# A change to a kernel

A Trainium2 kernel in Tile. Each change is traced through the code before it is run; then its result is given, and at the end why.

## The inputs

From the reference program:

~~~python
D_MODEL = 1024
BATCH = 1
SEQ = 512
DEPTH = 1
HEAD_DIM = 64
DIFF_HEADS = 4
DIFF_QK = 2 * HEAD_DIM
DIFF_V = 2 * HEAD_DIM
DIFF_WIDTH = DIFF_HEADS * DIFF_V
SWA_Q_HEADS = 8
SWA_KV_HEADS = 2
SWA_GROUP = SWA_Q_HEADS // SWA_KV_HEADS
SWA_WIDTH = SWA_Q_HEADS * HEAD_DIM
WINDOW = 128
BLOCK = 128
MIX_WIDTH = DIFF_WIDTH + SWA_WIDTH
N_ATT_HEADS = SWA_Q_HEADS + DIFF_HEADS
COL_DQ = DIFF_HEADS * DIFF_QK
COL_DK = DIFF_HEADS * DIFF_QK
COL_DV = DIFF_HEADS * DIFF_V
COL_SQ = SWA_Q_HEADS * HEAD_DIM
COL_SK = SWA_KV_HEADS * HEAD_DIM
COL_SV = SWA_KV_HEADS * HEAD_DIM
IN_WIDTH = COL_DQ + COL_DK + COL_DV + COL_SQ + COL_SK + COL_SV
SPLITS = (COL_DQ, COL_DQ + COL_DK, COL_DQ + COL_DK + COL_DV, COL_DQ + COL_DK + COL_DV + COL_SQ, COL_DQ + COL_DK + COL_DV + COL_SQ + COL_SK)
PEER_HEADS = 8
N_KEYS = 128
N_EXPERTS = N_KEYS * N_KEYS
PEER_QUERY = 256
PEER_HALF = PEER_QUERY // 2
PEER_TOPK = 16
PEER_CHUNK = 128
LN_EPS = 1e-5
DEEPNORM_ALPHA = (2 * DEPTH) ** 0.25
def setup_inputs(seed: int = 0) -> dict:
    key = jax.random.key(seed)
    ks = jax.random.split(key, 20)
    f32 = jnp.float32
    def nrm(k, shape, s):
        return jax.random.normal(k, shape, f32) * s
    col = jnp.arange(IN_WIDTH)
    is_v = ((col >= SPLITS[1]) & (col < SPLITS[2])) | (col >= SPLITS[4])
    col_scale = jnp.where(is_v, DEEPNORM_BETA, 1.0).astype(f32)
    L, D = DEPTH, D_MODEL
    return {
        "x": nrm(ks[0], (BATCH, SEQ, D), 1.0),
        "c": nrm(ks[1], (BATCH, D), 1.0),
        "w_ada": nrm(ks[2], (L, D, 6 * D), D ** -0.5),
        "b_ada": nrm(ks[3], (L, 6 * D), 0.01),
        "w_in": nrm(ks[4], (L, D, IN_WIDTH), D ** -0.5) * col_scale,
        "lambda_q1": nrm(ks[5], (L, HEAD_DIM), 0.1),
        "lambda_k1": nrm(ks[6], (L, HEAD_DIM), 0.1),
        "lambda_q2": nrm(ks[7], (L, HEAD_DIM), 0.1),
        "lambda_k2": nrm(ks[8], (L, HEAD_DIM), 0.1),
        "subln_g": 1.0 + nrm(ks[9], (L, DIFF_V), 0.02),
        "sinks": nrm(ks[10], (L, SWA_Q_HEADS), 0.5),
        "w_out": nrm(ks[11], (L, MIX_WIDTH, D), MIX_WIDTH ** -0.5 * DEEPNORM_BETA),
        "ln1_g": 1.0 + nrm(ks[12], (L, D), 0.02),
        "ln1_b": nrm(ks[13], (L, D), 0.02),
        "w_pq": nrm(ks[14], (L, D, PEER_HEADS * PEER_QUERY), D ** -0.5),
        "sub_keys": nrm(ks[15], (L, PEER_HEADS, 2, N_KEYS, PEER_HALF), PEER_HALF ** -0.5),
        "u_tab": nrm(ks[16], (L, N_EXPERTS, D), D ** -0.5 * DEEPNORM_BETA),
        "v_tab": nrm(ks[17], (L, N_EXPERTS, D), DEEPNORM_BETA),
        "ln2_g": 1.0 + nrm(ks[18], (L, D), 0.02),
        "ln2_b": nrm(ks[19], (L, D), 0.02),
    }
def setup_inputs(seed=0):
    import zlib
    import numpy as np
    out = dict(_drawn_inputs(seed))
    spreads = {}
    factors = {'b_ada': 4.283,
     'lambda_q1': 8.0,
     'lambda_k1': 3.389,
     'lambda_q2': 4.881,
     'lambda_k2': 6.329,
     'subln_g': 7.271,
     'sinks': 5.878,
     'ln2_g': 2.909,
     'ln2_b': 2.842}
    for name, (base, spread) in spreads.items():
        noise = np.random.default_rng([zlib.crc32(name.encode()), seed]).standard_normal(out[name].shape)
        drawn = base * np.exp(spread * noise) if base else spread * noise
        out[name] = __import__('jax').numpy.asarray(drawn.astype(out[name].dtype))
    for name, factor in factors.items():
        out[name] = (out[name] * factor).astype(out[name].dtype)
    return out
~~~

## The kernel

This version passes the check below. Parts that the changes do not touch are left out, as marked.

~~~python
import math
from contextlib import ExitStack
import numpy as np
import concourse.bass as bass
import concourse.tile as tile
from concourse import mybir
from concourse.masks import make_identity
from concourse._compat import with_exitstack
F32 = mybir.dt.float32
F32R = mybir.dt.float32r
BF = mybir.dt.bfloat16
I32 = mybir.dt.int32
U32 = mybir.dt.uint32
AF = mybir.ActivationFunctionType
OP = mybir.AluOpType
AX = mybir.AxisListType
P = 128
D = 1024
S = 512
NT = S // P
KB = D // P
H = 8
K16 = 16
NKEY = 128
DT = NT - 1
TD = DT * P
TG = 16
NTG = TD // TG
EPS = 1e-5
ALPHA = 2.0 ** 0.25
LAM0 = 0.8 - 0.6 * math.exp(-0.0)
LOWEST = -3.0e38
NB = 32
GB = 8
NS = 80
GRATE = 0.54
HU = 64
T0U = P + HU
TU = S - T0U
LAST = 6
GBUF = 5
RA = 1.6
RB = 1.9
RV = 1.45
@with_exitstack
def layer(ctx: ExitStack, tc: tile.TileContext, A, out, dbg=None):
    nc = tc.nc
    dma = nc.sync.dma_start
    dbg = dbg or {}
    const = ctx.enter_context(tc.tile_pool(name="const", bufs=1))
    stream = ctx.enter_context(tc.tile_pool(name="stream", bufs=1))
    hpool = ctx.enter_context(tc.tile_pool(name="hpool", bufs=1))
    dram = ctx.enter_context(tc.tile_pool(name="dram", bufs=1, space=bass.MemoryType.DRAM))
    ident = const.tile([P, P], F32, name="ident")
    make_identity(nc, ident)
    iota = const.tile([P, P], F32, name="iota")
    mhalf = const.tile([P, 1], F32, name="mhalf")
    nc.vector.memset(mhalf, -0.5)
    modc = const.tile([P, 48], F32, name="modc")
    bada = const.tile([P, 48], F32, name="bada")
    x1_d = [dram.tile([P, D], F32, name=f"x1_d{t}") for t in range(NT)]
    h2_d = [dram.tile([P, D], F32, name=f"h2_d{t}") for t in range(2)]
    g2_d = dram.tile([1, D], F32, name="g2_d")
    a_d = [dram.tile([P, TU], F32, name=f"a_d{e}") for e in range(NS)]
    g_d = dram.tile([NTG, P, NKEY, TG], F32, name="g_d")
    pace = [None]
    def paced(ins):
        if pace[0] is not None:
            tc.add_manual_dep(ins.ins, pace[0].ins.name,
                              mybir.DependencyInfo(mybir.DependencyClass.NoSync, mybir.DependencyReason.DATA),
                              reason="spread over the blocks")
    def split(src, shape, eng_hi=None):
        hi = stream.tile(shape, F32R, name="hi", tag="hi", bufs=3)
        lo = stream.tile(shape, F32R, name="lo", tag="lo", bufs=3)
        nc.scalar.copy(hi, src)
        split.last = nc.vector.tensor_sub(lo, src, hi.bitcast(F32))
        return hi, lo
    def load_raw(src, shape):
        raw = stream.tile(shape, F32, name="raw", tag="raw", bufs=3)
        dma(raw, src)
        return raw
    def mm3(ps, lh, ll, rh, rl, first, last):
        nc.tensor.matmul(ps, lh, rh, start=first, stop=False)
        nc.tensor.matmul(ps, lh, rl, start=False, stop=False)
        nc.tensor.matmul(ps, ll, rh, start=False, stop=last)
    def rsqrt_eps(pool, src, n, scale=1.0):
        v = pool.tile([P, n], F32, name="rs_v", tag="rs_v", bufs=4)
        nc.vector.tensor_scalar(v, src, scale, EPS, op0=OP.mult, op1=OP.add)
        r = pool.tile([P, n], F32, name="rs_r", tag="rs_r", bufs=4)
        nc.gpsimd.tensor_tensor(r, v, mhalf.to_broadcast([P, n]), op=OP.pow)
        return r
    def normalize(pool, pre, half):
        st = pool.tile([P, 2, 6], F32, name="ln_st", tag="ln_st", bufs=2)
        for i in range(2):
            half(slice(i * 512, (i + 1) * 512), i)
            nc.vector.bn_stats(st[:, i, :], pre[:, i * 512:(i + 1) * 512])
        mv = pool.tile([P, 2], F32, name="ln_mv", tag="ln_mv", bufs=2)
        nc.vector.bn_aggr(mv, st)
        r = rsqrt_eps(pool, mv[:, 1:2], 1)
        nc.vector.tensor_scalar(pre, pre, mv[:, 0:1], r, op0=OP.subtract, op1=OP.mult)
    hh = hpool.tile([P, KB, S], F32R, name="hh", tag="hh")
    hl = hpool.tile([P, KB, S], F32R, name="hl", tag="hl")
    pro = ExitStack()
    psA = pro.enter_context(tc.tile_pool(name="psA", bufs=8, space=bass.MemoryType.PSUM))
    def bank(shape=None):
        t = psA.tile([P, 512], F32, name="bank", tag="bank", bufs=8)
        return t
    def row_of(pool, cols, name):
        row = pool.tile([P, D], F32, name=name, tag=name)
        for g in range(2):
            ps = bank()
            for i in range(4):
                k = g * 4 + i
                nc.tensor.matmul(ps[:, i * P:(i + 1) * P], cols[:, k:k + 1].to_broadcast([P, P]), ident,
                                 start=True, stop=True)
            nc.scalar.copy(row[:, g * 512:(g + 1) * 512], ps)
        return row
    at_stack = ExitStack()
    mixp = at_stack.enter_context(tc.tile_pool(name="mixp", bufs=1, reuse_waits="tile"))
    mh = mixp.tile([P, KB, S], F32R, name="mh")
    ml = mixp.tile([P, KB, S], F32R, name="ml")
    gp_stack = ExitStack()
    at = gp_stack.enter_context(tc.tile_pool(name="at", bufs=1, reuse_waits="tile"))
    pg = gp_stack.enter_context(tc.tile_pool(name="pg", bufs=1, reuse_waits="tile"))
    csil = pg.tile([P, D], F32, name="csil")
    dma(csil, A["c"].partition_broadcast(P))
    nc.scalar.activation(csil, csil, AF.Silu)
    dma(bada, A["b_ada"])
    scale1 = const.tile([P, KB], F32, name="scale1")
    scale2 = const.tile([P, KB], F32, name="scale2")
    def gemv(which, b):
        n = which * KB + b
        c1 = slice(n, n + 1)
        w = pg.tile([P, D], F32, name="wada", tag="wada", bufs=3)
        dma(w, A["w_adaT"][n])
        junk = pg.tile([P, D], F32, name="junk", tag="junk", bufs=1)
        paced(nc.vector.scalar_tensor_tensor(junk, w, 1.0, csil, op0=OP.mult, op1=OP.mult, accum_out=modc[:, c1]))
        if which in (1, 4):
            sc = scale1 if which == 1 else scale2
            nc.vector.tensor_scalar(sc[:, b:b + 1], modc[:, c1], bada[:, c1], 1.0, op0=OP.add, op1=OP.add)
        else:
            nc.vector.tensor_add(modc[:, c1], modc[:, c1], bada[:, c1])
    def rest_mod():
        for w in (2, 4, 3, 5):
            for b in range(KB):
                gemv(w, b)
                yield
    def cols(which):
        return modc[:, which * KB:(which + 1) * KB]
    def drain(g, n=None):
        i = 0
        while n is None or i < n:
            try:
                next(g)
            except StopIteration:
                return False
            i += 1
        return True
    rest = rest_mod()
    dvn = at.tile([P, NT, 640], F32, name="dvn")
    def proj_T(src, pool, name, tag, bufs):
        hi, lo = split(load_raw(src, [P, KB, P]), [P, KB, P])
        ps = bank()
        for k in range(KB):
            mm3(ps, hi[:, k, :], lo[:, k, :], hh[:, k, :], hl[:, k, :], k == 0, k == KB - 1)
            if k % 2:
                yield
        t = pool.tile([P, S], F32, name=name, tag=tag, bufs=bufs)
        nc.scalar.copy(t, ps)
        return t
    pe_order = ExitStack()
    pe_order.enter_context(tc.manual_schedule(engines={mybir.EngineType.PE}))
    pv = [bank() for _ in range(NT)]
    pt4 = [bank() for _ in range(4)]
    for c in range(4):
        for j in range(2):
# ... lines 177 to 179 left out
            xt = pg.tile([P, S], F32, name="xt", tag="xt", bufs=2)
            dma(xt, A["xT"][:, k, :])
            if j == 0:
                dv_hl = split(load_raw(A["w_dv"][c], [P, 2, 512]), [P, 2, 512])
                t4_hl = split(load_raw(A["w_k4"][c], [P, 2, 512]), [P, 2, 512])
            nc.vector.tensor_scalar(xt, xt, scale1[:, k:k + 1], modc[:, k:k + 1], op0=OP.mult, op1=OP.add)
            nc.scalar.copy(hh[:, k, :], xt)
            nc.vector.tensor_sub(hl[:, k, :], xt, hh[:, k, :].bitcast(F32))
            for t in range(NT):
                ts_ = slice(t * P, (t + 1) * P)
                mm3(pv[t], hh[:, k, ts_], hl[:, k, ts_], dv_hl[0][:, j, :], dv_hl[1][:, j, :], k == 0, k == KB - 1)
            for t in range(4):
                ts_ = slice(t * P, (t + 1) * P)
                mm3(pt4[t], t4_hl[0][:, j, ts_], t4_hl[1][:, j, ts_], hh[:, k, :], hl[:, k, :], k == 0, k == KB - 1)
    qk4 = []
    for t in range(4):
        q = at.tile([P, S], F32, name="qk", tag="qk", bufs=6)
        nc.scalar.copy(q, pt4[t])
        qk4.append(q)
    for t in range(NT):
        nc.scalar.copy(dvn[:, t, 0:512], pv[t])
    dma(iota, A["iota"].partition_broadcast(P))
    subg = at.tile([P, P], F32, name="subg")
    dma(subg, A["subln_g"].partition_broadcast(P))
    nc.vector.tensor_scalar_mul(subg, subg, 1.0 - LAM0)
    sink = at.tile([P, 8], F32, name="sink")
    dma(sink, A["sinks"].partition_broadcast(P))
    lv = at.tile([P, 4, 64], F32, name="lv")
    dma(lv, A["lam"].partition_broadcast(P))
    lj = at.tile([P, 64], F32, name="lj")
    ls = at.tile([P, 2], F32, name="ls")
    for i in range(2):
        nc.vector.scalar_tensor_tensor(lj, lv[:, 2 * i, :], 1.0, lv[:, 2 * i + 1, :], op0=OP.mult, op1=OP.mult,
                                       accum_out=ls[:, i:i + 1])
    nc.scalar.activation(ls, ls, AF.Exp)
    nlam = at.tile([P, 1], F32, name="nlam")
    nc.vector.scalar_tensor_tensor(nlam, ls[:, 1:2], -LAM0, ls[:, 0:1], op0=OP.add, op1=OP.subtract)
    def to_mix_T(k, m):
        ps = bank()
        for t in range(NT):
            nc.tensor.transpose(ps[:, t * P:(t + 1) * P], m[:, t, :], ident)
        nc.scalar.copy(mh[:, k, :], ps)
        nc.vector.tensor_sub(ml[:, k, :], ps, mh[:, k, :].bitcast(F32))
    def small(name, shape):
        return at.tile(shape, F32, name=name, tag=name, bufs=3)
    def diff_a(h, dq, dk):
        bias = at.tile([P, S], F32, name="dbias", tag="dbias", bufs=2)
# ... lines 227 to 229 left out
        av = at.tile([P, 10, P], F32, name="a", tag="a", bufs=2)
        for qb in (3, 2, 1, 0):
            nk = (qb + 1) * P
            sm = []
            hs = slice(2 * qb, 2 * qb + 2)
            for m in range(2):
                j = 2 * qb + m
                rows = slice(64 * m, 64 * m + 64)
                ps = bank()
                nc.tensor.matmul(ps[:, :nk], dq[rows, qb * P:nk], dk[rows, :nk], start=True, stop=True)
                s = at.tile([P, S], F32, name="s", tag="s", bufs=4)
                pace[0] = nc.vector.tensor_tensor_reduce(s[:, :nk], ps[:, :nk], bias[:, (3 - qb) * P:], op0=OP.add, op1=OP.max,
                                               scale=0.125, scalar=LOWEST, accum_out=mx[:, j:j + 1])
                sm.append(s)
            fill()
            nc.vector.tensor_scalar_mul(nmx[:, hs], mx[:, hs], -1.0)
# ... lines 246 to 250 left out
            nc.vector.scalar_tensor_tensor(cc[:, qb:qb + 1], z[:, 2 * qb:2 * qb + 1], rz[:, 2 * qb + 1:2 * qb + 2],
                                           nlam, op0=OP.mult, op1=OP.mult)
            o0 = qb * (qb + 1) // 2
            a = av[:, o0:o0 + qb + 1, :].rearrange("p k c -> p (k c)")
            nc.vector.scalar_tensor_tensor(a, sm[1][:, :nk], cc[:, qb:qb + 1], sm[0][:, :nk],
                                           op0=OP.mult, op1=OP.add)
        return av, rz
    def diff_av(h, po, qb, aT):
        for kb in range(qb + 1):
            nc.tensor.matmul(po[:, qb * P:(qb + 1) * P], aT[:, kb * P:(kb + 1) * P],
                             dvn[:, kb, h * P:(h + 1) * P], start=(kb == 0), stop=(kb == qb))
    def diff_b(h, st):
# ... lines 263 to 265 left out
        o = at.tile([P, NT, P], F32, name="o", tag="o", bufs=2)
        po = bank()
        for qb in (3, 2, 1, 0):
# ... lines 269 to 273 left out
            aT = at.tile([P, S], F32, name="aT", tag="aT", bufs=3)
# ... lines 275 to 281 left out
        for qb in range(NT):
            oj = at.tile([P, P], F32, name="oj", tag="oj", bufs=1)
# ... lines 284 to 286 left out
        for qb in range(NT):
            nc.vector.scalar_tensor_tensor(o[:, qb, :], o[:, qb, :], r[:, qb:qb + 1], subg, op0=OP.mult, op1=OP.mult)
        return h, o
    def swa_a(j, sq, sk):
        bias = at.tile([P, 2, 256], F32, name="wbias", tag="wbias", bufs=2)
# ... lines 292 to 295 left out
        av = at.tile([P, NT, 2, 256], F32, name="a", tag="a", bufs=2)
        for qb in range(NT):
# ... lines 298 to 301 left out
            for g in range(2):
                rows = slice(64 * g, 64 * g + 64)
                pg_ = pss[g][:, :nk]
                nc.tensor.matmul(pg_, sq[rows, qb * P:(qb + 1) * P], sk[rows, k0 * P:(qb + 1) * P],
                                 start=True, stop=True)
            for g in range(2):
                pg_ = pss[g][:, :nk]
                pace[0] = nc.vector.tensor_tensor_reduce(s[:, g, :nk], pg_, bias[:, g, 256 - nk:], op0=OP.add, op1=OP.max,
                                               scale=0.125, scalar=LOWEST, accum_out=mx[:, qb, g:g + 1])
            if qb % 2:
# ... lines 312 to 322 left out
    def swa_av(po, qb, aT):
        k0 = max(qb - 1, 0)
        nkb = qb + 1 - k0
        for g in range(2):
            for kb in range(nkb):
                c0 = qb * P + 64 * g
                nc.tensor.matmul(po[:, c0:c0 + 64], aT[:, g, kb * P:(kb + 1) * P],
                                 dvn[:, k0 + kb, 512 + 64 * g:576 + 64 * g], start=(kb == 0), stop=(kb == nkb - 1))
    def swa_b(j, st):
        av, rz = st
        pend = None
        o = at.tile([P, NT, P], F32, name="o", tag="o", bufs=2)
        po = bank()
        for qb in range(NT):
# ... lines 337 to 344 left out
            aT = at.tile([P, 2, 256], F32, name="waT", tag="aT", bufs=3)
# ... lines 346 to 359 left out
    def out_mm(t, ks):
        ts_ = slice(t * P, (t + 1) * P)
        if t not in pw:
            pw[t] = [bank() for _ in range(2)]
        for k in ks:
            for f in range(2):
                fs = slice(f * 512, (f + 1) * 512)
                mm3(pw[t][f], mh[:, k, ts_], ml[:, k, ts_], wo[k][0][:, fs], wo[k][1][:, fs], k == 0, k == KB - 1)
            yield
    def qk(b):
        return proj_T(A["w_inT"][b], at, "qk", "qk", 6)
# ... lines 371 to 386 left out
    def fill():
        quota[0] += quota[1]
        while quota[0] >= 1.0:
            quota[0] -= 1.0
            if not drain(flow, 1):
                return
# ... lines 393 to 409 left out
    lt = at_stack.enter_context(tc.tile_pool(name="lt", bufs=1, reuse_waits="tile"))
    for k in range(KB):
        raw = load_raw(A["w_out"][k], [P, D])
        hi = lt.tile([P, D], F32R, name=f"wo_h{k}")
        lo = lt.tile([P, D], F32R, name=f"wo_l{k}")
        nc.scalar.copy(hi, raw)
        nc.vector.tensor_sub(lo, raw, hi.bitcast(F32))
        wo.append((hi, lo))
    ln1g = lt.tile([P, D], F32, name="ln1g")
    dma(ln1g, A["ln1_g"].partition_broadcast(P))
    ln1b = lt.tile([P, D], F32, name="ln1b")
    dma(ln1b, A["ln1_b"].partition_broadcast(P))
    lnc = lt.tile([P, 2, KB], F32, name="lnc")
    dma(lnc, A["ln1_c"])
    hs_c = lt.tile([P, 2, KB], F32, name="hs_c")
# ... lines 425 to 428 left out
    h2h = hpool.tile([P, KB, S], F32R, name="h2h", tag="hh")
    h2l = hpool.tile([P, KB, S], F32R, name="h2l", tag="hl")
    def post_ln(t):
        pre = lt.tile([P, D], F32, name="pre", tag="pre", bufs=2)
        xt = lt.tile([P, D], F32, name="xin", tag="xin", bufs=2)
        dma(xt, A["x"][t])
        def half(s, i):
            nc.vector.tensor_mul(pre[:, s], pw[t][i], g1row[:, s])
            nc.vector.scalar_tensor_tensor(pre[:, s], xt[:, s], ALPHA, pre[:, s], op0=OP.mult, op1=OP.add)
        normalize(lt, pre, half)
        return pre, xt
    def post_T(t, pre):
        for g in range(2):
            ps = bank()
            for j in range(4):
                k = 4 * g + j
                nc.tensor.transpose(ps[:, j * P:(j + 1) * P], pre[:, k * P:(k + 1) * P], ident)
            hT = lt.tile([P, 4, P], F32, name="hT", tag="hT", bufs=2)
            for j in range(4):
                k = 4 * g + j
                nc.scalar.activation(hT[:, j, :], ps[:, j * P:(j + 1) * P], AF.Identity,
                                     bias=hs_c[:, 1, k:k + 1], scale=hs_c[:, 0, k:k + 1])
            d = (slice(None), slice(4 * g, 4 * g + 4), slice(t * P, (t + 1) * P))
            nc.scalar.copy(h2h[d], hT)
            nc.vector.tensor_sub(h2l[d], hT, h2h[d].bitcast(F32))
    def post_x(t, pre, x1):
        nc.vector.tensor_mul(x1, pre, ln1g)
        nc.vector.tensor_add(x1, x1, ln1b)
        dma(x1_d[t], x1)
        if "x1" in dbg:
            dma(dbg["x1"][t * P:(t + 1) * P, :], x1)
        if t == 0:
            rows2.append(row_of(lt, scale2, "sc2row"))
            rows2.append(row_of(lt, cols(3), "sh2row"))
        if t < 2:
            n = P if t == 0 else HU
            nc.vector.tensor_mul(pre[0:n], x1[0:n], rows2[0][0:n])
            nc.vector.tensor_add(pre[0:n], pre[0:n], rows2[1][0:n])
            dma(h2_d[t][0:n], pre[0:n])
        if t == 1:
            g2row = row_of(lt, cols(5), "sc2row")
            dma(g2_d, g2row[0:1, :])
    rows2 = []
    ln = {}
# ... lines 473 to 490 left out
    gath = ctx.enter_context(tc.tile_pool(name="gath", bufs=1, reuse_waits="tile"))
    sel_stack = ExitStack()
    sel = sel_stack.enter_context(tc.tile_pool(name="sel", bufs=1, reuse_waits="tile"))
    vals = sel.tile([P, NT, 16, K16], F32, name="vals")
    idxs = sel.tile([P, NT, 16, K16], U32, name="idxs")
    lev = sel.tile([P, K16, K16], BF, name="lev")
    nc.vector.tensor_copy(lev, iota[:, 0:K16, None].to_broadcast([P, K16, K16]))
    def top16(src, v, ix):
        nc.vector.max(v[:, 0:8], src)
        nc.vector.max_index(ix[:, 0:8], v[:, 0:8], src)
        nc.vector.match_replace(src, v[:, 0:8], src, LOWEST)
        nc.vector.max(v[:, 8:16], src)
        nc.vector.max_index(ix[:, 8:16], v[:, 8:16], src)
    q_stack = ExitStack()
    pq = q_stack.enter_context(tc.tile_pool(name="pq", bufs=1, reuse_waits="tile"))
    skT = pq.tile([P, 16, NKEY], F32, name="skT")
    dma(skT, A["skT"])
    def scores(b, qT):
        ps = bank()
        for t in range(NT):
            nc.tensor.matmul(ps[:, t * P:(t + 1) * P], qT[:, t * P:(t + 1) * P], skT[:, b, :], start=True, stop=True)
        so = pq.tile([P, NT, NKEY], F32, name="so", tag="so", bufs=4)
        nc.scalar.copy(so.rearrange("p t n -> p (t n)"), ps)
        for t in (1, 2, 3, 0):
            top16(so[:, t, :], vals[:, t, b, :], idxs[:, t, b, :])
    early = {}
    def u_split(e):
        return split(load_raw(A["u_T"][e], [P, KB, P]), [P, KB, P])
    prev = None
    for b in range(16):
        raw = load_raw(A["w_pqT"][b], [P, KB, P])
        hi, lo = split(raw, [P, KB, P])
        ps = bank()
        for k in range(KB):
            mm3(ps, hi[:, k, :], lo[:, k, :], h2h[:, k, :], h2l[:, k, :], k == 0, k == KB - 1)
        qT = pq.tile([P, S], F32, name="qT", tag="qT", bufs=3)
# ... lines 527 to 534 left out
    pro.close()
    psB_stack = ExitStack()
    psq = [psB_stack.enter_context(tc.tile_pool(name="psB", bufs=1, space=bass.MemoryType.PSUM, reuse_waits="tile")), 4, 4]
    ring_stack = ExitStack()
    ring = ring_stack.enter_context(tc.tile_pool(name="ring", bufs=1, side="right", reuse_waits="tile"))
    acts = {}
    pace_next = [pace[0]]
    def accbank():
        return psq[0].tile([P, 512], F32, name="acc", tag="acc", bufs=psq[2])
    def topk(t, pool):
        v4 = vals[:, t].rearrange("p (h two) k -> p h two k", two=2)
        ixb = sel.tile([P, H, 2, K16], BF, name="ixb", tag="ixb", bufs=1)
        nc.vector.tensor_copy(ixb, idxs[:, t].rearrange("p (h two) k -> p h two k", two=2))
        cand = sel.tile([P, H, 80], F32, name="cand", tag="cand", bufs=1)
        nc.vector.tensor_tensor(cand[:, :, 0:16], v4[:, :, 0, 0:1].to_broadcast([P, H, 16]), v4[:, :, 1, :], op=OP.add)
        nc.vector.tensor_tensor(cand[:, :, 16:72].rearrange("p h (a b) -> p h a b", b=8),
                                v4[:, :, 0, 1:8, None].to_broadcast([P, H, 7, 8]),
                                v4[:, :, 1, None, 0:8].to_broadcast([P, H, 7, 8]), op=OP.add)
        nc.vector.tensor_tensor(cand[:, :, 72:80], v4[:, :, 0, 8:16], v4[:, :, 1, 0:1].to_broadcast([P, H, 8]),
                                op=OP.add)
        yield 1.1
        tv = sel.tile([P, H, K16], F32, name="tv", tag="tv", bufs=1)
        tp = sel.tile([P, H, K16], U32, name="tp", tag="tp", bufs=1)
# ... lines 558 to 560 left out
        pf = sel.tile([P, H, K16], F32, name="pf", tag="pf", bufs=1)
        pu = sel.tile([P, H, K16], U32, name="pu", tag="pu", bufs=1)
        ex = sel.tile([P, H, K16], F32, name="ex", tag="ex", bufs=1)
        qf = sel.tile([P, H, K16], F32, name="qf", tag="qf", bufs=1)
        ab = sel.tile([P, 2, H, K16], BF, name="ab", tag="ab", bufs=1)
        nc.vector.tensor_copy(pf, tp)
        nc.vector.tensor_scalar(pu, pf, 8.0, 8.0, op0=OP.max, op1=OP.subtract)
        nc.vector.tensor_scalar(pu, pu, 3, None, op0=OP.logical_shift_right)
        nc.vector.tensor_copy(qf, pu)
        nc.vector.tensor_scalar(ex, pf, 72.0, 0.0, op0=OP.subtract, op1=OP.max)
        nc.vector.tensor_add(ab[:, 0], qf, ex)
        nc.vector.scalar_tensor_tensor(ex, qf, 8.0, ex, op0=OP.mult, op1=OP.add)
        nc.vector.tensor_scalar(qf, pf, 16.0, 8.0, op0=OP.is_ge, op1=OP.mult)
        nc.vector.tensor_sub(pf, pf, qf)
        nc.vector.tensor_sub(ab[:, 1], pf, ex)
        yield 1.8
        i01 = sel.tile([P, 2, H, K16], F32, name=f"i01_{t}")
        for s in range(2):
            ixx = pool.tile([P, H, K16, K16], BF, name="ixx", tag="go", bufs=2)
            nc.scalar.copy(ixx, ixb[:, :, s, :, None].to_broadcast([P, H, K16, K16]))
            eq = pool.tile([P, H, K16, K16], BF, name="eq", tag="go", bufs=2)
# ... lines 582 to 590 left out
        g = sel.tile([P, H, K16], F32, name=f"g{t}")
        nc.vector.tensor_sub(g, tv, tv[:, :, 0:1].to_broadcast([P, H, K16]))
        nc.scalar.activation(g, g, AF.Exp)
        zg = sel.tile([P, H], F32, name="zg", tag="zg", bufs=1)
        nc.vector.tensor_reduce(zg, g, axis=AX.X, op=OP.add)
        nc.vector.reciprocal(zg, zg)
        nc.vector.tensor_mul(g, g, zg[:, :, None].to_broadcast([P, H, K16]))
        yield 1.0
        return i01, g
    iota8 = sel.tile([P, P, 8], BF, name="iota8")
    nc.scalar.copy(iota8, iota[:, :, None].to_broadcast([P, P, 8]))
    def make_g(t, pool):
        i01, g = best[t]
        ps = accbank()
        nc.tensor.transpose(ps[:, 0:P], i01[:, 0].rearrange("p h k -> p (h k)"), ident)
        nc.tensor.transpose(ps[:, P:2 * P], i01[:, 1].rearrange("p h k -> p (h k)"), ident)
        nc.tensor.transpose(ps[:, 2 * P:3 * P], g.rearrange("p h k -> p (h k)"), ident)
        iT = pool.tile([P, 3, P], F32, name="iT", tag="iT", bufs=1)
        nc.scalar.copy(iT.rearrange("p a t -> p (a t)"), ps[:, :3 * P])
        iTb = pool.tile([P, P], BF, name="iTb", tag="iTb", bufs=1)
        nc.scalar.copy(iTb, ps[:, :P])
        for tg in range(P // TG):
            stage = pool.tile([P, NKEY, TG], F32, name="stage", tag="stage", bufs=2)
            for q in range(TG // 8):
                t0 = tg * TG + q * 8
                oh0 = pool.tile([P, P, 8], BF, name="oh0", tag="oh0", bufs=2)
                nc.vector.tensor_tensor(oh0, iTb[:, None, t0:t0 + 8].to_broadcast([P, P, 8]), iota8, op=OP.is_equal)
                oh1 = pool.tile([P, 8, P], F32, name="oh1", tag="oh1", bufs=2)
                nc.vector.tensor_tensor(oh1, iT[:, 1, t0:t0 + 8, None].to_broadcast([P, 8, P]),
                                        iota[:, None, :].to_broadcast([P, 8, P]), op=OP.is_equal)
                go = pool.tile([P, 8, P], F32, name="go", tag="go", bufs=2)
                for i in range(8):
                    nc.scalar.activation(go[:, i, :], oh0[:, :, i], AF.Copy, scale=iT[:, 2, t0 + i:t0 + i + 1])
                for u in range(2):
                    ps = accbank()
                    for i in range(4):
                        nc.tensor.matmul(ps[:, i * P:(i + 1) * P], oh1[:, 4 * u + i, :], go[:, 4 * u + i, :],
                                         start=True, stop=True)
                    w = q * 8 + u * 4
                    nc.scalar.copy(
                        stage[:, :, w:w + 4].rearrange("p i t -> p t i"), ps.rearrange("p (t i) -> p t i", t=4))
                if q < TG // 8 - 1:
                    yield
            dma(g_d[(t - 1) * (P // TG) + tg], stage)
            yield
    best = {}
    budget = [0.0]
    acc0 = gath.tile([P, D], F32, name="acc0")
    h2n = gath.tile([P, D], F32, name="h2n")
    w0 = gath.tile([P, P], F32, name="w0")
    weighted = []
    def numbers(t):
        i01, g = best[t]
        ef = gath.tile([P, P], F32, name="ef", tag="ef", bufs=1)
        nc.vector.scalar_tensor_tensor(ef, i01[:, 0].rearrange("p h k -> p (h k)"), float(NKEY),
                                       i01[:, 1].rearrange("p h k -> p (h k)"), op0=OP.mult, op1=OP.add)
        ei = gath.tile([P, P], I32, name=f"ei{t}")
        nc.vector.tensor_copy(ei, ef)
        return ei
    def all_topk(pool):
        for t in (1, 2, 3, 0):
            best[t] = yield from topk(t, pool)
            if t < 2:
                lists[t] = numbers(t)
                if t == 0:
                    nc.vector.tensor_copy(w0, best[0][1].rearrange("p h k -> p (h k)"))
                yield 0.5
    def all_g(pool, tk):
        for t in (2, 3):
            while t not in best:
                budget[0] -= next(tk, 0.0)
            yield from make_g(t, pool)
        while not weighted:
            yield
        yield from make_g(1, pool)
    lists = {}
    def fetch(tab, idx, j):
        b = gath.tile([P, D], F32, name="gb", tag="gb", bufs=GBUF)
        nc.gpsimd.indirect_dma_start(out=b, out_offset=None, in_=A[tab],
                                     in_offset=bass.IndirectOffsetOnAxis(ap=idx[:, j:j + 1], axis=0))
        return b
    def dot(b, acc):
        paced(nc.vector.scalar_tensor_tensor(b, b, 1.0, h2n, op0=OP.mult, op1=OP.mult, accum_out=acc))
    def gather_part():
        ei = lists[1]
        eip = gath.tile([P, HU], I32, name="eip")
# ... lines 677 to 680 left out
        dots = gath.tile([P, HU], F32, name="dots1")
# ... lines 682 to 685 left out
        far = gath.tile([P, HU], F32, name="far")
        dma(far[0:HU], dots[HU:P])
        g = best[1][1].rearrange("p h k -> p (h k)")
        nc.vector.tensor_mul(g[0:HU, 0:HU], g[0:HU, 0:HU], dots[0:HU])
        nc.vector.tensor_mul(g[0:HU, HU:P], g[0:HU, HU:P], far[0:HU])
        weighted.append(True)
        yield 0.3
    def gather_tile():
        ei = lists[0]
        dots = gath.tile([P, P], F32, name="dots0")
# ... lines 696 to 701 left out
        for j in range(P):
            b = fetch("v_tab", ei, j)
            if j == 0:
                paced(nc.vector.tensor_scalar_mul(acc0, b, w0[:, 0:1]))
            else:
                paced(nc.vector.scalar_tensor_tensor(acc0, b, w0[:, j:j + 1], acc0, op0=OP.mult, op1=OP.add))
            yield 1.2
    def gathers():
        yield from gather_part()
        while 0 not in lists:
            yield None
        yield from gather_tile()
    def pull(gen, us):
        while us > 0:
            try:
                cost = next(gen)
            except StopIteration:
                return us
            if cost is None:
                return 0.0
            us -= cost
        return us
    def u_block(e):
        hi, lo = early.pop(e) if e in early else u_split(e)
        ps = psq[0].tile([P, TU], F32, name="st", tag="st", bufs=psq[1])
        for k in range(KB):
            mm3(ps, hi[:, k, :], lo[:, k, :], h2h[:, k, T0U:], h2l[:, k, T0U:], k == 0, k == KB - 1)
        pace[0], pace_next[0] = pace_next[0], split.last
        if NB <= e < NB + NS:
            a = ring.tile([P, TU], F32, name="a_s", tag="a_s", bufs=3)
        elif e < NB:
            a = ring.tile([P, TU], F32, name="a_r", tag="a_r", bufs=NB)
        else:
            a = late[0].tile([P, TU], F32, name="a_l", tag="a_l", bufs=NKEY - NB - NS)
        nc.scalar.activation(a, ps, AF.Gelu)
        acts[e] = a
    def keep(e):
        if NB <= e < NB + NS:
            nc.scalar.dma_start(a_d[e - NB], acts[e])
            acts[e] = None
    g_stack = ExitStack()
    gp = g_stack.enter_context(tc.tile_pool(name="gp", bufs=1, reuse_waits="tile"))
    tk = all_topk(gp)
    gg = all_g(gp, tk)
    c1 = c2 = 0.0
    gt = gathers()
    late = []
    for e in range(NKEY):
        if e == NB + NS:
            pull(tk, 1e9)
            while not weighted:
                next(gt)
            drain(gg)
            g_stack.close()
            sel_stack.close()
            late.append(ctx.enter_context(tc.tile_pool(name="late", bufs=1, reuse_waits="tile")))
        u_block(e)
        keep(e)
        if e < NB + NS:
            budget[0] = pull(tk, budget[0] + (2.6 if 1 not in best else 1.6 if 2 not in best else 0.7))
        if 2 in best and e < NB + NS:
            c1 += GRATE
            while c1 >= 1.0:
                c1 -= 1.0
                drain(gg, 1)
        if 1 in lists:
            c2 = pull(gt, c2 + (RA if not weighted else RB))
    psB_stack.close()
    psq[:] = ctx.enter_context(tc.tile_pool(name="psC", bufs=1, space=bass.MemoryType.PSUM, reuse_waits="tile")), 2, 6
    v_stack = ExitStack()
    vp = v_stack.enter_context(tc.tile_pool(name="vp", bufs=1, reuse_waits="tile"))
    pacc = [[accbank() for _ in range(2)] for _ in range(DT)]
    order = list(range(NB)) + list(range(NB + NS, NKEY)) + list(range(NB, NB + NS))
    def g_load(e):
        if e // GB % 2 == 0:
            gl = vp.tile([P, NTG, GB * TG], F32, name="gl", tag="gl", bufs=1)
        else:
            gl = hpool.tile([P, NTG, GB * TG], F32, name="gl2", tag="hh")
        nc.scalar.dma_start(gl, g_d.rearrange("g p i t -> p g (i t)")[:, :, e * TG:(e + GB) * TG])
        return gl
    gls = {order[0]: g_load(order[0])}
    def v_block(n):
        e = order[n]
        gl = gls[e - e % GB]
        raw = load_raw(A["v_blk"][e], [P, D])
        if n < NKEY - 4:
            hi, lo = split(raw, [P, D])
        else:
            hi, lo = (b[:, n - NKEY + 4, :] for b in tail[1:])
            nc.scalar.copy(hi, raw)
            nc.vector.tensor_sub(lo, raw, hi.bitcast(F32))
        a = acts.pop(e)
        if a is None:
            a = vp.tile([P, TU], F32, name="a_b", tag="a_b", bufs=4)
            dma(a, a_d[e - NB])
        w = vp.tile([P, TD], F32, name="w", tag="w", bufs=2)
        i = e % GB
        nc.scalar.copy(w[:, 0:HU].rearrange("p (g t) -> p g t", t=TG), gl[:, 0:HU // TG, i * TG:(i + 1) * TG])
        nc.vector.tensor_mul(w[:, HU:].rearrange("p (g t) -> p g t", t=TG), a.rearrange("p (g t) -> p g t", t=TG),
                             gl[:, HU // TG:, i * TG:(i + 1) * TG])
        wp, nb = (vp, 4) if n < NKEY - 3 else (tail[0], 3)
        wh = wp.tile([P, TD], F32R, name="wh", tag="wh", bufs=nb)
        wl = wp.tile([P, TD], F32R, name="wl", tag="wl", bufs=nb)
        nc.scalar.copy(wh, w)
        pace[0], pace_next[0] = pace_next[0], nc.vector.tensor_sub(wl, w, wh.bitcast(F32))
        return n, hi, lo, wh, wl
    def v_mm(t, n, hi, lo, wh, wl, halves=(0, 1)):
        ts_ = slice(t * P, (t + 1) * P)
        for f in halves:
            fs = slice(f * 512, (f + 1) * 512)
            mm3(pacc[t][f], wh[:, ts_], wl[:, ts_], hi[:, fs], lo[:, fs], n == 0, n == NKEY - 1)
    c2 = 0.0
    tail = [None]
    last = []
    for n in range(NKEY):
        if n % GB == 0 and n + GB < NKEY:
            gls[order[n + GB]] = g_load(order[n + GB])
        c2 = pull(gt, c2 + RV)
        if n == NKEY - 16:
            ring_stack.close()
            fin = ctx.enter_context(tc.tile_pool(name="fin", bufs=1, side="right", reuse_waits="tile"))
            tail[0] = fin
            g2r, ln2g, ln2b = (fin.tile([P, D], F32, name=nm) for nm in ("g2r", "ln2g", "ln2b"))
            dma(g2r, g2_d[0].partition_broadcast(P))
            dma(ln2g, A["ln2_g"].partition_broadcast(P))
            dma(ln2b, A["ln2_b"].partition_broadcast(P))
            xr = [fin.tile([P, D], F32, name=f"xr{t}") for t in range(NT)]
            for t in range(NT):
                dma(xr[t], x1_d[t])
            pre = [h2n] + [fin.tile([P, D], F32, name=f"pre{t}") for t in range(DT)]
            hi4 = hpool.tile([P, 4, D], F32R, name="hi4", tag="hh")
            lo4 = hpool.tile([P, 4, D], F32R, name="lo4", tag="hl")
            tail += [hi4, lo4]
        if n == NKEY - 12:
            pull(gt, 1e9)
            def finish(t, src):
                def half(s, f):
                    nc.vector.tensor_mul(pre[t][:, s], src[f], g2r[:, s])
                    nc.vector.scalar_tensor_tensor(pre[t][:, s], xr[t][:, s], ALPHA, pre[t][:, s],
                                                   op0=OP.mult, op1=OP.add)
                normalize(vp, pre[t], half)
                for f in range(2):
                    fs = slice(f * 512, (f + 1) * 512)
                    nc.vector.tensor_mul(pre[t][:, fs], pre[t][:, fs], ln2g[:, fs])
                    nc.vector.tensor_add(pre[t][:, fs], pre[t][:, fs], ln2b[:, fs])
                    dma(out[t][:, fs], pre[t][:, fs])
            finish(0, (acc0[:, 0:512], acc0[:, 512:1024]))
        blk = v_block(n)
        if n < NKEY - LAST:
            for t in range(DT):
                v_mm(t, *blk)
        else:
            last.append(blk)
    for t in range(DT):
        for f in range(2):
            for blk in last:
                v_mm(t, *blk, halves=(f,))
        finish(t + 1, pacc[t])
    v_stack.close()
def layout(inp):
    c = np.ascontiguousarray
# ... lines 863 to 870 left out
    def kblk(w):
        n = w.shape[1] // P
        return c(w.reshape(KB, P, n, P).transpose(2, 1, 0, 3))
    qk = [w_in[:, 0:1024]]
    sq = w_in[:, 1536:2048].reshape(D, 2, 4, 64)
    qk.append(sq.transpose(0, 2, 1, 3).reshape(D, 512))
    qk.append(w_in[:, 2048:2304])
    arr["w_inT"] = kblk(np.concatenate(qk, axis=1))
    arr["w_dv"] = c(w_in[:, 1024:1536].reshape(4, 2, P, 512).transpose(0, 2, 1, 3))
# ... lines 880 to 887 left out
    arr["ln1_c"] = c(np.stack([np.asarray(inp[k])[0].reshape(KB, P).T for k in ("ln1_g", "ln1_b")], axis=1))
    for k in ("ln1_g", "ln1_b", "ln2_g", "ln2_b"):
        arr[k] = c(np.asarray(inp[k])[0])
    arr["w_pqT"] = kblk(np.asarray(inp["w_pq"])[0])
    arr["skT"] = c(np.asarray(inp["sub_keys"])[0].reshape(16, NKEY, P).transpose(2, 0, 1))
    u = np.asarray(inp["u_tab"])[0]
    v = np.asarray(inp["v_tab"])[0]
    arr["u_tab"] = c(u)
    arr["v_tab"] = c(v)
    arr["u_T"] = c(u.reshape(NKEY, P, KB, P).transpose(0, 3, 2, 1))
    arr["v_blk"] = c(v.reshape(NKEY, P, D))
    arr["iota"] = np.arange(P, dtype=np.float32)
    slopes = np.exp2((-8.0 * np.arange(1, 13) / 12).astype(np.float32)).astype(np.float32)
# ... lines 901 to 907 left out
def build(arrays, dbg_shapes=None):
    import concourse.bacc as _bacc
    nc = _bacc.Bacc("TRN2", target_bir_lowering=False, num_devices=1)
    A = {n: nc.dram_tensor(n, a.shape, mybir.dt.from_np(a.dtype), kind="ExternalInput").ap()
         for n, a in arrays.items()}
    out = nc.dram_tensor("out", (NT, P, D), F32, kind="ExternalOutput").ap()
    dbg = {n: nc.dram_tensor(n, s, F32, kind="ExternalOutput").ap() for n, s in (dbg_shapes or {}).items()}
    with tile.TileContext(nc) as tc:
        layer(tc, A, out, dbg)
    return nc
def kernel(**inputs):
    from concourse.bass_utils import run_bass_kernel_spmd as _run
    arrays = layout(inputs)
    nc = build(arrays)
    r = _run(nc, [arrays], core_ids=[0])
    return r.results[0]["out"].reshape(1, S, D)
~~~

## The check

Each version is built for the chip and then run in the instruction-level simulator with its race detector on. The run must end, and the outputs must be finite and agree with the reference within bounds. A version can fail by a data race, a semaphore race, a deadlock, NaN or inf, wrong values, a read of memory that it has not written, or a refusal by the build. The simulator fills memory that was never written with NaN and refuses most reads of bytes that still belong to an earlier tile. Tile gives a tile its slot at its first write; tiles of one tag take their slots in the order in which the code first writes them, while other ready work may be reordered; a deadlock over slots is found when the kernel is built.

## Change 1, to the kernel above

~~~diff
--- before.py
+++ after.py
@@ -33,7 +33,7 @@
 NB = 32
 GB = 8
 NS = 80
-GRATE = 0.54
+GRATE = 0.56
 HU = 64
 T0U = P + HU
 TU = S - T0U
@@ -41,7 +41,8 @@
 GBUF = 5
 RA = 1.6
 RB = 1.9
-RV = 1.45
+RV = 1.55
+GP = 6
 @with_exitstack
 def layer(ctx: ExitStack, tc: tile.TileContext, A, out, dbg=None):
     nc = tc.nc
@@ -75,10 +76,16 @@
         nc.scalar.copy(hi, src)
         split.last = nc.vector.tensor_sub(lo, src, hi.bitcast(F32))
         return hi, lo
+    queue = [None]
     def load_raw(src, shape):
         raw = stream.tile(shape, F32, name="raw", tag="raw", bufs=3)
-        dma(raw, src)
+        queue[0] = dma(raw, src)
         return raw
+    def queued(ins):
+        tc.add_manual_dep(ins.ins, queue[0].ins.name,
+                          mybir.DependencyInfo(mybir.DependencyClass.NoSync, mybir.DependencyReason.DATA),
+                          reason="behind the block's load")
+        return ins
     def mm3(ps, lh, ll, rh, rl, first, last):
         nc.tensor.matmul(ps, lh, rh, start=first, stop=False)
         nc.tensor.matmul(ps, lh, rl, start=False, stop=False)
@@ -89,7 +96,7 @@
         r = pool.tile([P, n], F32, name="rs_r", tag="rs_r", bufs=4)
         nc.gpsimd.tensor_tensor(r, v, mhalf.to_broadcast([P, n]), op=OP.pow)
         return r
-    def normalize(pool, pre, half):
+    def normalize(pool, pre, half, raw=False):
         st = pool.tile([P, 2, 6], F32, name="ln_st", tag="ln_st", bufs=2)
         for i in range(2):
             half(slice(i * 512, (i + 1) * 512), i)
@@ -97,6 +104,8 @@
         mv = pool.tile([P, 2], F32, name="ln_mv", tag="ln_mv", bufs=2)
         nc.vector.bn_aggr(mv, st)
         r = rsqrt_eps(pool, mv[:, 1:2], 1)
+        if raw:
+            return mv, r
         nc.vector.tensor_scalar(pre, pre, mv[:, 0:1], r, op0=OP.subtract, op1=OP.mult)
     hh = hpool.tile([P, KB, S], F32R, name="hh", tag="hh")
     hl = hpool.tile([P, KB, S], F32R, name="hl", tag="hl")
@@ -631,7 +640,7 @@
                         stage[:, :, w:w + 4].rearrange("p i t -> p t i"), ps.rearrange("p (t i) -> p t i", t=4))
                 if q < TG // 8 - 1:
                     yield
-            dma(g_d[(t - 1) * (P // TG) + tg], stage)
+            nc.scalar.dma_start(g_d[(t - 1) * (P // TG) + tg], stage)
             yield
     best = {}
     budget = [0.0]
@@ -746,6 +755,19 @@
     c1 = c2 = 0.0
     gt = gathers()
     late = []
+    order = list(range(NB)) + list(range(NB + NS, NKEY)) + list(range(NB, NB + NS))
+    v_stack = ExitStack()
+    gls = {}
+    gv = g_d.rearrange("g p i t -> p g (i t)")
+    def g_piece(m, i):
+        e = order[m]
+        if i == 0:
+            if m // GB % 2 == 0:
+                gls[e] = vp.tile([P, NTG, GB * TG], F32, name="gl", tag="gl", bufs=1)
+            else:
+                gls[e] = hpool.tile([P, NTG, GB * TG], F32, name="gl2", tag="hh")
+        gs = slice(i * NTG // GP, (i + 1) * NTG // GP)
+        queued(dma(gls[e][:, gs], gv[:, gs, e * TG:(e + GB) * TG]))
     for e in range(NKEY):
         if e == NB + NS:
             pull(tk, 1e9)
@@ -755,10 +777,13 @@
             g_stack.close()
             sel_stack.close()
             late.append(ctx.enter_context(tc.tile_pool(name="late", bufs=1, reuse_waits="tile")))
+            vp = v_stack.enter_context(tc.tile_pool(name="vp", bufs=1, reuse_waits="tile"))
         u_block(e)
+        if 0 <= e - NKEY + 2 * GP + 1 < 2 * GP and (e - NKEY) % 2:
+            g_piece(0, (e - NKEY + 2 * GP + 1) // 2)
         keep(e)
         if e < NB + NS:
-            budget[0] = pull(tk, budget[0] + (2.6 if 1 not in best else 1.6 if 2 not in best else 0.7))
+            budget[0] = pull(tk, budget[0] + (2.6 if 1 not in best else 1.2 if 2 not in best else 0.7))
         if 2 in best and e < NB + NS:
             c1 += GRATE
             while c1 >= 1.0:
@@ -768,18 +793,7 @@
             c2 = pull(gt, c2 + (RA if not weighted else RB))
     psB_stack.close()
     psq[:] = ctx.enter_context(tc.tile_pool(name="psC", bufs=1, space=bass.MemoryType.PSUM, reuse_waits="tile")), 2, 6
-    v_stack = ExitStack()
-    vp = v_stack.enter_context(tc.tile_pool(name="vp", bufs=1, reuse_waits="tile"))
     pacc = [[accbank() for _ in range(2)] for _ in range(DT)]
-    order = list(range(NB)) + list(range(NB + NS, NKEY)) + list(range(NB, NB + NS))
-    def g_load(e):
-        if e // GB % 2 == 0:
-            gl = vp.tile([P, NTG, GB * TG], F32, name="gl", tag="gl", bufs=1)
-        else:
-            gl = hpool.tile([P, NTG, GB * TG], F32, name="gl2", tag="hh")
-        nc.scalar.dma_start(gl, g_d.rearrange("g p i t -> p g (i t)")[:, :, e * TG:(e + GB) * TG])
-        return gl
-    gls = {order[0]: g_load(order[0])}
     def v_block(n):
         e = order[n]
         gl = gls[e - e % GB]
@@ -793,7 +807,7 @@
         a = acts.pop(e)
         if a is None:
             a = vp.tile([P, TU], F32, name="a_b", tag="a_b", bufs=4)
-            dma(a, a_d[e - NB])
+            queued(dma(a, a_d[e - NB]))
         w = vp.tile([P, TD], F32, name="w", tag="w", bufs=2)
         i = e % GB
         nc.scalar.copy(w[:, 0:HU].rearrange("p (g t) -> p g t", t=TG), gl[:, 0:HU // TG, i * TG:(i + 1) * TG])
@@ -814,20 +828,18 @@
     tail = [None]
     last = []
     for n in range(NKEY):
-        if n % GB == 0 and n + GB < NKEY:
-            gls[order[n + GB]] = g_load(order[n + GB])
         c2 = pull(gt, c2 + RV)
         if n == NKEY - 16:
             ring_stack.close()
             fin = ctx.enter_context(tc.tile_pool(name="fin", bufs=1, side="right", reuse_waits="tile"))
             tail[0] = fin
             g2r, ln2g, ln2b = (fin.tile([P, D], F32, name=nm) for nm in ("g2r", "ln2g", "ln2b"))
-            dma(g2r, g2_d[0].partition_broadcast(P))
-            dma(ln2g, A["ln2_g"].partition_broadcast(P))
-            dma(ln2b, A["ln2_b"].partition_broadcast(P))
+            queued(dma(g2r, g2_d[0].partition_broadcast(P)))
+            queued(dma(ln2g, A["ln2_g"].partition_broadcast(P)))
+            queued(dma(ln2b, A["ln2_b"].partition_broadcast(P)))
             xr = [fin.tile([P, D], F32, name=f"xr{t}") for t in range(NT)]
             for t in range(NT):
-                dma(xr[t], x1_d[t])
+                queued(dma(xr[t], x1_d[t]))
             pre = [h2n] + [fin.tile([P, D], F32, name=f"pre{t}") for t in range(DT)]
             hi4 = hpool.tile([P, 4, D], F32R, name="hi4", tag="hh")
             lo4 = hpool.tile([P, 4, D], F32R, name="lo4", tag="hl")
@@ -839,14 +851,18 @@
                     nc.vector.tensor_mul(pre[t][:, s], src[f], g2r[:, s])
                     nc.vector.scalar_tensor_tensor(pre[t][:, s], xr[t][:, s], ALPHA, pre[t][:, s],
                                                    op0=OP.mult, op1=OP.add)
-                normalize(vp, pre[t], half)
+                mv, r = normalize(vp, pre[t], half, raw=True)
                 for f in range(2):
                     fs = slice(f * 512, (f + 1) * 512)
-                    nc.vector.tensor_mul(pre[t][:, fs], pre[t][:, fs], ln2g[:, fs])
-                    nc.vector.tensor_add(pre[t][:, fs], pre[t][:, fs], ln2b[:, fs])
+                    nc.vector.scalar_tensor_tensor(pre[t][:, fs], pre[t][:, fs], mv[:, 0:1], ln2g[:, fs],
+                                                   op0=OP.subtract, op1=OP.mult)
+                    nc.vector.scalar_tensor_tensor(pre[t][:, fs], pre[t][:, fs], r, ln2b[:, fs],
+                                                   op0=OP.mult, op1=OP.add)
                     dma(out[t][:, fs], pre[t][:, fs])
             finish(0, (acc0[:, 0:512], acc0[:, 512:1024]))
         blk = v_block(n)
+        if n % GB < GP and n - n % GB + GB < NKEY:
+            g_piece(n - n % GB + GB, n % GB)
         if n < NKEY - LAST:
             for t in range(DT):
                 v_mm(t, *blk)
~~~

### Trace

1. The hunks, in diff order.
   - Constants: `GRATE` 0.54 to 0.56, `RV` 1.45 to 1.55, new `GP = 6`.
   - `load_raw` records its DMA in `queue[0]`. New `queued(ins)` adds a NoSync edge that places `ins` behind that DMA. The tag is "raw", bufs=3.
   - `normalize` gains `raw`, which returns `mv, r` before the final scaling.
   - `make_g`: the store of `stage` to `g_d` moves to the ScalarE queue.
   - `order`, `v_stack`, `gls` and `gv` move above the u loop. `g_piece` loads tile "gl" (vp) or "gl2" (hpool tag "hh") in six slices.
   - `vp` opens at e = 112. First pieces are issued inside the u loop, and the `topk` pacing goes from 1.6 to 1.2.
   - `g_load` is removed.
   - `v_block`: the load of `a_b` is queued.
   - The fin loads are queued, and the loop-top `g_load` is removed.
   - `finish`: two fused operations replace the scaling. After `v_block(n)` come pieces for the next group.

2. Pacing constants. They only alter how many generator steps run per block. At e = 112 the lines `pull(tk, 1e9)`, `while not weighted` and `drain(gg)` still finish the selection and all of `g_d`, and `pull(gt, 1e9)` at n = 116 finishes the gathers. The values cannot leave work undone.

3. The store of `stage`. Is `g_d` complete before a piece reads it? The stores are traced before `g_stack.close()` at e = 112, and the first piece comes later. Both go through the same DRAM tile, so Tile orders the reads behind the stores whichever queue issues them. Queue order is not relied on.

4. First pieces. The test is `0 <= e - 128 + 13 < 12` with `e - 128` odd, so e = 115, 117, 119, 121, 123, 125 give i = 0..5. With `NTG` = 24, each slice has 4 groups: 0:4 up to 20:24. All of "gl" is written before `v_block(0)` reads it. `vp` exists from e = 112, so the name is bound.

5. Space and stack. Before the change `vp` already stood above `late` with `ring` still open on the right, and `ring` still closes at n = 112. The tags and sizes are the same. "gl" is 24 x 128 x 4 = 12288 bytes, below the 16384 of "hh". Opening `vp` earlier adds no bytes beside those pools.

6. Parity of groups. Formerly `e // GB % 2`, now `m // GB % 2`. Order places e = 0..31 at n = 0..31, 112..127 at 32..47 and 32..111 at 48..127. For m = 32, e = 112, both parities are even. For m = 48, e = 32, both are even. For m = 120, e = 104, 104 // 8 = 13 and 120 // 8 = 15, both odd. The slot choice is unchanged, and `gls[e - e % GB]` finds the key because each group start is a multiple of 8.

7. Middle trips. At n = 8..13 the pieces for m = 16 write "gl" again. Its readers were `v_block(0..7)`, all traced earlier, so the single slot can be released. Pieces for m = 8 at n = 0..5 take "hh" from `h2h`, whose last reader is `u_block(127)`. Those are closed, since the readers are all traced before the pieces.

8. `finish`. `(pre - mean) * ln2g`, then `* r + ln2b`, equals the old result algebraically. `mv[:, 0:1]` and `r` are [P, 1] fp32, and the tensors are SBUF fp32, legal for VectorE. `r` is written by GpSimd in `rsqrt_eps` before the read, with Tile adding the wait.

9. Last trips of "hh". Pieces for m = 120 are written at n = 112..117 into "gl2" on "hh", which has one slot. Its readers are `v_block(120)` to `v_block(127)`. `hi4` has tag "hh" too. Its `tile()` call stands at n = 112, but the slot comes with the first write, `nc.scalar.copy(hi, raw)` at n = 124. That copy therefore needs "gl2" released, after the reads in `v_block(127)`. Is this already a cycle? The reads of gl at 124..127 need `gl`, `a` and `w`, not `hi`, so they can be scheduled ahead of the `hi4` copy. The wh tiles allow it: 121..124 occupy four in vp, 125..127 three in fin, and 121 and earlier are consumed by `v_mm` in the loop. `a_b` has 4 slots for 124..127. Without the new edges it resolves.

10. The raw slots at the same place. Blocks 124, 125 and 126 take the three "raw" slots, since 121..123 free theirs through the ordinary `split` (hi/lo slots come free from `v_mm` of blocks 118 to 120). `load_raw` of block 127 needs one of these three slots. Raw(124), and likewise raw(125) and raw(126), is released only after `nc.scalar.copy(hi, raw)` and `tensor_sub(lo, raw, ...)` of its block, which write and read `hi4`.

11. The new edge. In `v_block(127)`, e = order[127] = 111, which lies in 32..111, so `keep` set `acts[111] = None` and `a` is loaded: `queued(dma(a, a_d[e - NB]))`. At this point `queue[0]` is the load of raw(127). The direction follows `paced`, which uses the same argument order to hold the new instruction behind an earlier one, and the reason text reads "behind the block's load". So the load of a(127) must come after the load of raw(127).

12. Does that close a ring? Load a(127) comes after load raw(127). Load raw(127) needs raw(124), raw(125) or raw(126) released. Each of these needs its block's copy to `hi4`. That needs "gl2" of m = 120 released. That needs `nc.vector.tensor_mul(w[:, HU:]..., a..., gl...)` of block 127, which needs a(127). The ring is closed, and no reordering breaks it: each link is a slot release, a data dependence or the manual edge. A NoSync class does not help, because the edge still fixes the issue order.

13. Could `hi4` or raw escape the ring? `lo4` is on "hl", free after `h2l`, but the release of raw(124) also needs the `hi` copy. "raw" has bufs=3 and "hh" has no bufs argument in a pool with `bufs=1`. Block 127 takes the else branch at `if n < NKEY - 4`, as does 124, so neither uses stream "hi". No line breaks this ring.

14. Remaining places. The fin loads are queued behind raw(111), which needs nothing from fin. Pieces at n = 112..117 are queued behind raw(112..117), whose slots free through `split` and earlier `v_mm`. Neither forms a cycle.

15. Weighing. The cycle over "raw", "hh" and the queued `a_b` load of block 127 holds on every schedule and should be found while the kernel is built, before any value is computed. No earlier refusal, race or unwritten read appeared in the printed lines. Left-out lines in `make_g`, `topk` and others do not touch this ring. The expected outcome is a deadlock over slots.

Verdict before the run: it deadlocks (chance of passing: 5 in 100).

### Result

The version deadlocked.

~~~text
DeadlockException: Deadlock detected!
Tile hi4_14685 (needed by I-15180, InstTensorCopy from kernel.py::805) is waiting for a slot of tag 'hh' of pool 'hpool' (bufs=1); all of that tag's slots are held by gl2_14702.
Tile raw_15217 (needed by I-15218, InstDMACopy from kernel.py::82) is waiting for a slot of tag 'raw' (without tag= or offset=, a tile's tag is its name) of pool 'stream' (bufs=3); all of that tag's slots are held by raw_15178, raw_15191, raw_15204.
If the tiles on a line above must be live at the same time, raise bufs= for their tag or give some of them another tag.
  line 937, in kernel: nc = build(arrays)
  line 931, in build: with tile.TileContext(nc) as tc:
~~~

## Trying a fix

Steps 9 to 12 found this ring. `hi4_14685` waits for `gl2_14702` in tag "hh"; `raw_15217`, block 127's, waits behind `raw_15178`, `raw_15191` and `raw_15204` of blocks 124 to 126. Only block 127's queued load closes it, so only that edge must go.

~~~diff
--- before.py
+++ after.py
@@ -808,5 +808,7 @@
         if a is None:
             a = vp.tile([P, TU], F32, name="a_b", tag="a_b", bufs=4)
-            queued(dma(a, a_d[e - NB]))
+            ld = dma(a, a_d[e - NB])
+            if n < NKEY - 1:
+                queued(ld)
         w = vp.tile([P, TD], F32, name="w", tag="w", bufs=2)
         i = e % GB
~~~

The load of block 127 can now run as soon as block 123 frees its `a_b` slot, so the last read of `gl2` completes and `hi4` gets "hh". Blocks 124 to 126 keep their edges: their raw slots come from 121 to 123, which use `split`. No tile or byte is added. The risk left is a fault in the other queued loads, the early `vp` or a left-out line that the deadlock hid; it weighs little. Chance of passing: 88 in 100.

The patched version passed the check.

The run confirms that dropping block 127's edge lets the build order every slot and the values agree; the patched version was not run on a chip. It cures the fault and gives up one edge of the change. By the code, the edge of block 127 could instead be pointed at the load of raw(126), whose slot comes from raw(123) and needs no copy into `hi4`; that form was not run. The change's other hunks were not tested alone.

## Why change 1 failed

The code and the message together decide this. A NoSync edge on a load still fixes issue order, so the held load inherits every slot wait of the load that it follows. The edge comes from the added `queued(dma(a, a_d[e - NB]))`. Before the change `dma(a, a_d[e - NB])` had no such edge, so a(127) could be issued while raw(127) waited, and "gl2" could drain.

On a chip. The build stops while the instructions are being ordered, so no program exists and nothing reaches a chip.

The trace in hindsight. The forecast was right. Step 12 decided it, with step 10 supplying the three raw slots and step 11 the edge. One remark in step 15 is false and has no bearing on the forecast: it speaks of left-out lines in `make_g`, which is printed in full. The result settles that step 9's doubt becomes a real cycle with the edge added, and supports step 11's reading of the edge's direction, taken from `paced`. The patched version passed with the edge of block 127 alone removed, which bears out step 14 on the remaining queued loads.

To carry over. When a manual ordering edge holds an instruction behind the first write of a tile in a rotating slot, follow that slot back through its previous holders, above all at trips where buffers change tag. Check that a slot can be released without the held instruction, counting waits that pass through data, other slots and other edges.
